# A change to a kernel

A Trainium2 kernel in raw Bass. Each change is traced through the code before it is run; then its result is given, and at the end why.

## The inputs

From the reference program:

~~~python
D_MODEL = 1024
BATCH = 1
SEQ = 512
DEPTH = 1
CHUNK = 64
Q_BLOCK = 128
N_BRANCH = 3
ATTN_HEADS = 8
ATTN_HEAD_DIM = 64
ATTN_WIDTH = ATTN_HEADS * ATTN_HEAD_DIM
POOL_WINDOWS = (2, 4, 8, 16)
POOL_GROUPS = 4
POOL_WIDTH = 512
POOL_GROUP_DIM = POOL_WIDTH // POOL_GROUPS
CONV_WIDTH = 512
CONV_K = 3
FFN_HIDDEN = -(-(8 * D_MODEL) // (3 * 256)) * 256
RMS_EPS = 1e-6
NEG_INF = -1e30
IN_SPLITS = (ATTN_WIDTH, ATTN_WIDTH, ATTN_WIDTH, ATTN_HEADS, POOL_WIDTH,
             CONV_WIDTH, CONV_WIDTH, CONV_WIDTH, N_BRANCH * D_MODEL)
IN_COLS = sum(IN_SPLITS)
IN_SPLIT_POINTS = tuple(int(p) for p in np.cumsum(IN_SPLITS)[:-1])
kernel_name = "hybrid_fox_pool_shortconv_gated_block"
_drawn_inputs = setup_inputs
def setup_inputs(seed: int = 0) -> dict:
    key = jax.random.key(seed)
    ks = jax.random.split(key, 18)
    f32 = jnp.float32
    def nrm(k, shape, fan_in):
        return jax.random.normal(k, shape, f32) * (fan_in ** -0.5)
    return {
        "x": jax.random.normal(ks[0], (BATCH, SEQ, D_MODEL), f32),
        "attn_norm": 1.0 + 0.05 * jax.random.normal(ks[1], (DEPTH, D_MODEL), f32),
        "w_in": nrm(ks[2], (DEPTH, D_MODEL, IN_COLS), D_MODEL),
        "b_forget": jax.random.uniform(ks[3], (DEPTH, ATTN_HEADS), f32, 1.0, 4.0),
        "b_gate": 0.1 * jax.random.normal(ks[4], (DEPTH, N_BRANCH * D_MODEL), f32),
        "w_proj_attn": nrm(ks[5], (DEPTH, ATTN_WIDTH, D_MODEL), ATTN_WIDTH),
        "pool_w": nrm(ks[6], (DEPTH, POOL_GROUPS, POOL_GROUP_DIM, POOL_GROUP_DIM), POOL_GROUP_DIM),
        "pool_scale": 1.0 + 0.1 * jax.random.normal(ks[7], (DEPTH, POOL_WIDTH), f32),
        "w_proj_pool": nrm(ks[8], (DEPTH, POOL_WIDTH, D_MODEL), POOL_WIDTH),
        "conv_w": nrm(ks[9], (DEPTH, CONV_K, CONV_WIDTH), CONV_K),
        "w_proj_conv": nrm(ks[10], (DEPTH, CONV_WIDTH, D_MODEL), CONV_WIDTH),
        "w_out": nrm(ks[11], (DEPTH, D_MODEL, D_MODEL), D_MODEL),
        "ffn_norm": 1.0 + 0.05 * jax.random.normal(ks[12], (DEPTH, D_MODEL), f32),
        "w_gate_up": nrm(ks[13], (DEPTH, D_MODEL, 2 * FFN_HIDDEN), D_MODEL),
        "w_down": nrm(ks[14], (DEPTH, FFN_HIDDEN, D_MODEL), FFN_HIDDEN),
        "final_norm": 1.0 + 0.05 * jax.random.normal(ks[15], (D_MODEL,), f32),
    }
def setup_inputs(seed=0):
    import zlib
    import numpy as np
    out = dict(_drawn_inputs(seed))
    spreads = {}
    factors = {}
    for name, (base, spread) in spreads.items():
        noise = np.random.default_rng([zlib.crc32(name.encode()), seed]).standard_normal(out[name].shape)
        drawn = base * np.exp(spread * noise) if base else spread * noise
        out[name] = __import__('jax').numpy.asarray(drawn.astype(out[name].dtype))
    for name, factor in factors.items():
        out[name] = (out[name] * factor).astype(out[name].dtype)
    return out
~~~

## The kernel

This version passes the check below. Parts that the changes do not touch are left out, as marked.

~~~python
from contextlib import ExitStack
import concourse.bass as bass
from concourse import mybir
ALU = mybir.AluOpType
ACT = mybir.ActivationFunctionType
F32 = mybir.dt.float32
F32R = mybir.dt.float32r
I32 = mybir.dt.int32
AX_X = mybir.AxisListType.X
P = 128
SLOTS = 3
UB = 8
EPS = 1e-6
NEG_INF = -1e30
STAGES = [("norm", 1, 0), ("front", 1, 9), ("pair", 4, 5), ("mix", 1, 6), ("rounds", 1, 90),
          ("out", 1, 8),
          ("ffn_first", 1, 2), ("ffn_head", 1, 6), ("turns", 1, 105),
          ("ffn_last", 1, 6), ("down", 1, 77)]
# ... lines 19 to 21 left out
LATER = ("out", "ffn_first", "ffn_head", "turns")
# ... lines 23 to 25 left out
LAST_STAGES = ("ffn_last", "down")
RAISED = {
    "free0": dict(front=1, pair=2, mix=1, out=2, ffn_first=1, ffn_head=1, ffn_last=1),
    "free1": dict(front=1, pair=2, mix=1, out=2, ffn_first=1, ffn_head=1, ffn_last=1),
    "free2": dict(front=1, pair=1, mix=1, out=2, ffn_head=1, ffn_last=1),
    "free3": dict(front=1, pair=5, mix=1, out=2, ffn_head=1, ffn_last=1),
    "free4": dict(front=2, pair=4, mix=2, out=2, ffn_head=1, ffn_last=1),
    "free5": dict(front=3, pair=4, mix=1, out=2, ffn_head=1, ffn_last=1),
    "free6": dict(front=2, pair=4, mix=1, out=2, ffn_first=1),
    "free7": dict(norm=1, front=2, pair=1, out=2),
    "full0": dict(norm=2, out=2, down=1), "full1": dict(norm=2, out=2),
    "full2": dict(norm=2, out=2, down=3),
    "full3": dict(norm=2, pair=5, out=1, down=1),
    "full4": dict(pair=4, out=2, down=2),
    "full5": dict(front=2, pair=4, out=2, down=1),
    "full6": dict(front=1, pair=4, out=2, ffn_first=1, down=2),
    "full7": dict(norm=1, front=1, pair=1, out=1),
# ... lines 43 to 52 stand in the diff
    first = 0
    for s, times, units in STAGES:
        if s == name:
            return first, units
        first += times * units
def count(what, stage, i, k):
    before = 0
    for s, times, _ in STAGES:
        if s == stage:
            return before + i * RAISED[what].get(s, 0) + k
        before += times * RAISED[what].get(s, 0)
# ... lines 64 to 74 left out
def hybrid_block(nc, x, attn_norm, w_in, b_forget, b_gate, w_proj_attn, pool_w, pool_scale,
# ... lines 76 to 78 left out
    S, D = x.shape
# ... lines 80 to 83 left out
    TB, DB, WB, FB = S // P, D // P, AW // P, FH // P
    POOL_WINDOWS = (2, 4, 8, 16)
    PAD = max(POOL_WINDOWS)
    SCALE = float(HD) ** -0.5
# ... lines 88 to 94 left out
    V_ATTN, V_FFN, V_GATE = 0, DB, 2 * DB
    V_SCALE = V_GATE + 3 * DB
    V_CONV = V_SCALE + WB
    N_VECS = V_CONV + conv_k * WB
    with ExitStack() as ctx:
        def sb(name, shape, dt=F32):
            return ctx.enter_context(nc.sbuf_tensor(name, shape, dt))
        def sem(name):
            return ctx.enter_context(nc.semaphore(name))
        operands = sb("operands", [P, (DB + FB) * 2 * S + S], F32R)
        big_y = sb("big_y", [P, DB * S])
# ... lines 106 to 108 left out
        big_x = sb("big_x", [P, DB * S])
# ... lines 110 to 130 left out
        x2_kept = nc.dram_tensor("x2_kept", [S, D], F32, kind="Internal").ap()
# ... lines 132 to 136 left out
        vecs = sb("vecs", [P, N_VECS])
# ... lines 138 to 141 left out
        stat = sb("stat", [P, 64])
# ... lines 143 to 151 left out
        H_HI, H_LO = opnd(0, DB)
# ... lines 153 to 168 left out
        PAIR, V_BANK = S // 2, 4
# ... lines 170 to 172 left out
        def half_rows(a):
            return slice(a * HD, (a + 1) * HD)
        def values(i, a, j):
            at = (2 * i + a) * S + j * P
            return sums_lo[:, at:at + P]
        def value_parts(t, low):
# ... lines 179 to 185 stand in the diff
        def value_rows(t):
            return banks[V_BANK + t][:].rearrange("p (i a c) -> p i a c", i=WB, c=HD)
        def pt_at(j):
            return PT_AT[j] + (P if j == TB - 1 else 0)
        def opd(at, index, n=S):
            return operands[:, bass.ds(at + index * S, n)]
# ... lines 192 to 203 left out
        def two(tile, step):
            return tile.rearrange("p (s c) -> p s c", c=TW)[:, 0:step + 1:step, :]
# ... lines 206 to 227 left out
        HALF = D // 2
# ... lines 229 to 248 left out
        TURNS_AT, TURN_SLOT = stage_of("turns")[0], stage_of("turns")[0] % SLOTS
# ... lines 250 to 273 left out
        def gate_bias(br, block):
            return vecs[:, V_GATE + br * DB + block:V_GATE + br * DB + block + 1]
# ... lines 276 to 281 left out
        F_LOW, F_COLS, F_ROWS = 32, 40, ((0, 0), (1, 0), (0, 2), (1, 2))
        vec_rows = work[0:N_VECS, PAD + 5 * S:PAD + 5 * S + P]
        pw_raw = big_y[:, 0:4 * P]
# ... lines 285 to 287 left out
        f_hi, f_lo = [big_y[r:r + H, F_AT:F_AT + S] for r in (0, F_LOW)]
        RSTD, DIAG = big_y[:, 0:S], big_y[:, S:2 * S]
# ... lines 290 to 294 left out
        NU = stage_of("down")[0]
        U_2, U_3, U_4 = NU + 2 * R, NU + 5 * R, NU + 6 * R
        AB, DB_, FB_, EB = (2, 3), (6, 7), (4, 5), (0, 1)
        SPARE, SPARE_AT = 2 * SLOTS, 2 * DB * S - D
# ... lines 299 to 304 left out
        SS_OUT, SS_DOWN, SS_LAST = 48, 56, 20
# ... lines 306 to 313 left out
        def tok(buf, t, c):
            return buf[:, t * D + c * HALF:t * D + (c + 1) * HALF]
        final_g = work[:, FG * S:FG * S + D]
        banks = [ctx.enter_context(nc.psum_tensor(f"bank{b}", [P, S], F32)) for b in range(8)]
        x_in = [sem(f"x_in{t}") for t in range(TB)]
# ... lines 319 to 330 left out
        full = [sem(f"full{b}") for b in range(8)]
        free = [sem(f"free{b}") for b in range(8)]
        op_hi, op_lo = sem("op_hi"), sem("op_lo")
        scalar_tile, vector_tile = sem("scalar_tile"), sem("vector_tile")
        row_max, exp_done, probs = sem("row_max"), sem("exp_done"), sem("probs")
        v_lo_part = sem("v_lo_part")
        vector_step = sem("vector_step")
        consts = sem("consts")
        pool_w_hi, pool_w_lo = sem("pool_w_hi"), sem("pool_w_lo")
        stored = sem("stored")
        x2_done, x2_square, x2_var = sem("x2_done"), sem("x2_square"), sem("x2_var")
        x2_rstd, out_left, out_right = sem("x2_rstd"), sem("out_left"), sem("out_right")
# ... lines 343 to 348 stand in the diff
        hid2_hi, hid2_lo = sem("hid2_hi"), sem("hid2_lo")
        hid3_hi, hid3_lo = sem("hid3_hi"), sem("hid3_lo")
        summed = sem("summed")
        added = sem("added")
        sums_done, sums_hi_done, sums_lo_done = sem("sums_done"), sem("sums_hi_done"), sem("sums_lo_done")
        weight_summed = sem("weight_summed")
        kept, posted, gates = sem("kept"), sem("posted"), sem("gates")
# ... lines 356 to 368 left out
        def wait_full(eng, b, stage, i, k):
            eng.wait_ge(full[b], count(f"full{b}", stage, i, k))
        def wait_unit(eng, stage, i, j):
            eng.wait_ge(used, unit(stage, i, j)[0] + 1)
        def wait_free(eng, b, stage, i, k):
            eng.wait_ge(free[b], count(f"free{b}", stage, i, k))
        block = ctx.enter_context(nc.Block())
        @block.sync
        def _(sp):
            def load(stage, i, j, halves, width=P):
# ... lines 379 to 384 left out
                elif stage == "ffn_last" and j < SLOTS:
                    v, part, sums = ((-2, F22, 3), (-1, F21, 4), (-1, F22, 4))[j]
                    v += len(TURNS)
                    sp.wait_ge(w_lo, turn_part(v, part) + 1)
                    sp.wait_ge(turn_summed, 4 * v + sums)
                    sp.sem_inc(loads_begun, 1)
                elif not (stage == "front" and n < SLOTS):
# ... lines 392 to 406 left out
            def load_x(t):
                sp.dma_start(big_x[:, t * D:(t + 1) * D], x[t * P:(t + 1) * P, :]
                             ).then_inc(x_in[t], 16)
            load_x(0)
            load_x(1)
            for src, at in ((attn_norm, V_ATTN), (ffn_norm, V_FFN), (b_gate, V_GATE),
# ... lines 413 to 427 left out
            wait_full(sp, 3, "norm", 0, 2)
# ... lines 429 to 554 left out
        def _(pool):
# ... lines 556 to 576 left out
            for n, (a, row) in enumerate(F_ROWS):
                r = (1 - a) * HD + row
                nc.gpsimd.tensor_tensor(stat[:, F_COLS + n:F_COLS + n + 1], ident[:, r:r + 1],
                                        ident[:, r + 1:r + 2], ALU.add).then_inc(f_consts, 1)
# ... lines 581 to 583 left out
            for t in range(TB):
                root(t, x1_var, x1_rstd)
            pool.wait_ge(f_rows, 4)
            pool.wait_ge(vector_tile, count("vector_tile", "front", 0, 2))
            for i in range(WB):
                if i > 0:
                    pool.wait_ge(full[6], count("full6", "pair", i - 1, 2))
                for a in range(2):
                    h, at = 2 * i + a, (1 - a) * HD
                    f_pair = big_y[h:h + F_LOW + 1:F_LOW, F_AT:F_AT + S]
# ... lines 594 to 604 left out
        def _(pe):
# ... lines 606 to 626 left out
            def whole(b, stage, i, j, k, hi, lo):
                s = unit_ready(stage, i, j)
                begin(b, stage, i, k)
                mm = product(b, s, [(c, c) for c in range(UB)], hi, lo, True, True)
                mm.then_inc(used, 1)
            pe.wait_ge(consts, 4)
# ... lines 633 to 639 stand in the diff
                tr = turn(t, k + 4)
                if t % 2:
                    tr.then_inc(full[k], 1)
            def value_block(k, tiles):
                j, n = k // 2, k % 2
                s = unit("front", 0, j)[1]
                w = slice(n * HALF, (n + 1) * HALF)
                for t in tiles:
# ... lines 648 to 651 left out
                    nc.tensor.matmul(to, op(H_HI + at, P), whi[:, s, w], start=k == 0, stop=False)
                    nc.tensor.matmul(to, op(H_HI + at, P), wlo[:, s, w], start=False, stop=False)
                    mm = nc.tensor.matmul(to, op(H_LO + at, P), whi[:, s, w], start=False,
# ... lines 655 to 659 left out
            def early_block(k):
# ... lines 661 to 665 left out
                for t in range(2):
                    if k == 0:
                        begin(V_BANK + t, "front", 0, 1)
                    nc.tensor.matmul(banks[V_BANK + t][:], op(H_HI + at[t], P), whi[:, s, w],
                                     start=k == 0, stop=False)
                pe.wait_ge(*((first_lo, 1) if k == 0 else (w_lo, n + 1)))
                for t in range(2):
                    nc.tensor.matmul(banks[V_BANK + t][:], op(H_HI + at[t], P), wlo[:, s, w],
                                     start=False, stop=False)
                pe.wait_ge(token_lo, k + 1)
                for t in range(2):
                    nc.tensor.matmul(banks[V_BANK + t][:], op(H_LO + at[t], P), whi[:, s, w],
                                     start=False, stop=False)
# ... lines 679 to 696 stand in the diff
                    turn_pair(t, k)
            value_block(5, (1,))
            for j in range(3):
                token_block(2 * j, 1)
                token_block(2 * j + 1, 1).then_inc(used, 1)
            unit_ready("front", 0, 3)
# ... lines 703 to 705 left out
            def pool_map(g):
# ... lines 707 to 715 left out
                nc.tensor.matmul(banks[b][:], op(PW_LO)[:, w], op(dh), start=False, stop=True
                                 ).then_inc(full[b], 1)
            def pool_in(g):
                b, use = POOL_IN[g]
                whole(b, "front", 0, VALUE_UNITS + g, use, H_HI, H_LO)
# ... lines 721 to 728 left out
            for k in range(DB):
                w = whi[:, s, k * P:(k + 1) * P]
                nc.tensor.matmul(banks[F_BANK][:], w, op(H_HI + k * S), start=(k == 0), stop=False)
                mm = nc.tensor.matmul(banks[F_BANK][:], w, op(H_LO + k * S), start=False,
# ... lines 733 to 736 left out
            for i in range(WB):
                whole(0, "pair", i, 0, 1, H_HI, H_LO)
                whole(1, "pair", i, 1, 1, H_HI, H_LO)
                s = unit_ready("pair", i, 2)
                begin(2, "pair", i, 1)
                product(2, s, [(c, c) for c in range(6)], H_HI, H_LO, True, False)
# ... lines 743 to 746 left out
                for a in range(2):
                    if a == 1:
                        product(2, s, [(6, 6)], H_HI, H_LO, False, False)
                    for b in range(TB):
# ... lines 751 to 755 left out
                        nc.tensor.matmul(dst, op(Q2[a] + b * P, P), op(K2[a], n),
                                         start=False, stop=True).then_inc(full[3 + b], 1)
                product(2, s, [(7, 7)], H_HI, H_LO, False, True
                        ).then_inc(used, 1)
                whole(0, "pair", i, 3, 2, H_HI, H_LO)
                def turn_probs(a):
                    pe.wait_ge(probs, count("probs", "pair", i, a + 1))
                    for j in range(TB):
                        begin(3 + j, "pair", i, 3 + a)
                        for b in range(j, TB):
                            at = a * L_COLS + L_AT[b] + j * P
                            tr = nc.tensor.transpose(banks[3 + j][:, b * P:(b + 1) * P],
                                                     big_y[:, at:at + P], ident[:])
                        tr.then_inc(full[3 + j], 1)
                s = unit_ready("pair", i, 4)
                begin(1, "pair", i, 2)
                product(1, s, [(c, c) for c in range(4)], H_HI, H_LO, True, False)
                turn_probs(0)
                product(1, s, [(c, c) for c in range(4, 6)], H_HI, H_LO, False, False)
                turn_probs(1)
                product(1, s, [(c, c) for c in range(6, 8)], H_HI, H_LO, False, True
                        ).then_inc(used, 1)
                for a, b, k in ((0, 7, 1), (1, 3, 5)):
# ... lines 779 to 789 left out
                    mm.then_inc(full[b], 1)
# ... lines 791 to 828 left out
            def project_part(r, j, m):
                br = ROUNDS[r][1]
                pe.wait_ge(w_lo, weight_part(r, j) + 1)
                if r == 0:
                    if m == 0:
                        pe.wait_ge(op_lo, count("op_lo", "pair", 3, 3))
                        wait_free(pe, YIELDS[0], "mix", 0, 1)
# ... lines 836 to 848 left out
            for r in range(len(ROUNDS)):
                a, b, d = TRIO[r % 2]
                if r == 0:
                    for x in (a, b, d):
                        wait_free(pe, x, "mix", 0, 1)
                elif r == 1:
                    wait_free(pe, a, "mix", 0, 2)
                    wait_free(pe, b, "mix", 0, 1)
                    wait_free(pe, d, "mix", 0, 1)
# ... lines 858 to 888 left out
            def turn_x1(c):
                for t in range(TB):
                    wait_free(pe, 4 * c + t, "out", 0, 1)
                for m in range(4 * c, 4 * c + 4):
                    for t in range(TB):
                        tr = nc.tensor.transpose(banks[m][:, t * P:(t + 1) * P],
                                                 big_x[:, t * D + m * P:t * D + (m + 1) * P],
                                                 ident[:])
                    tr.then_inc(full[m], 1)
            for j in range(8):
# ... lines 899 to 910 left out
                for t in range(TB):
# ... lines 912 to 917 left out
                    if n == 3 and t < TB - 1:
                        mm.then_inc(full[4 * c + t], 1)
# ... lines 920 to 938 left out
            pe.wait_ge(vector_tile, count("vector_tile", "ffn_first", 0, 1))
# ... lines 940 to 942 left out
            nc.tensor.matmul(banks[6][:], ones_r[:], diag_r[:, S:2 * S], start=False, stop=True
                             ).then_inc(full[6], 1)
# ... lines 945 to 985 left out
            for v in range(len(TURNS)):
                a, b, d = TRIO2[v % 2]
                if v == 0:
                    for x in (a, b):
                        wait_free(pe, x, "ffn_head", 0, 1)
                    wait_free(pe, d, "ffn_first", 0, 1)
                elif v == 1:
                    wait_free(pe, a, "out", 0, 2)
                    for x in (b, d):
                        wait_free(pe, x, "ffn_head", 0, 1)
# ... lines 996 to 1011 left out
            gate_up("ffn_last", 0, 0)
            pe.wait_ge(turn_gates, 2 * len(TURNS))
            pe.wait_ge(turn_posted, 4 * len(TURNS))
            for j in range(1, 3):
                gate_up("ffn_last", 0, j)
# ... lines 1017 to 1023 left out
            def both(pair, high, low, u, r, adds=None, onto=False, raises=1):
                pe.wait_ge(w_lo, u + 1)
                for m in range(2):
                    if r == 0 and not onto:
                        begin(pair[m], "down", 0, 1)
# ... lines 1029 to 1031 left out
                    if r == R - 1 and m == 0:
                        mm.then_inc(full[pair[m]], 1)
# ... lines 1034 to 1056 left out
            mm.then_inc(full[FB_[0]], 1)
# ... lines 1058 to 1060 left out
            mm.then_inc(full[FB_[1]], 1)
            pe.wait_ge(added, 14)
            for piece, b in zip(PIECES[TB - 1], LAST_BANKS):
# ... lines 1064 to 1066 left out
                mm.then_inc(full[b], 1)
        @block.scalar
        def _(act):
            def split_hi(stage, i, j):
# ... lines 1071 to 1074 left out
                elif stage == "ffn_last" and j < SLOTS:
                    act.wait_ge(used, turn_part(len(TURNS) - 1, (F1, F22, F4)[j]) + 1)
                elif not (stage == "front" and n < SLOTS):
                    act.wait_ge(used, n - SLOTS + 1)
                nc.scalar.copy(whi[:, s, :], raw[:, s, :]).then_inc(w_hi, 1)
            def operand_hi(dst, src, scale=1.0):
                nc.scalar.activation(dst, src, ACT.Copy, scale=scale).then_inc(op_hi, 1)
            def tile(dst, src, func, **kw):
                return nc.scalar.activation(dst, src, func, **kw).then_inc(scalar_tile, 1)
            nc.scalar.preload_act_table_set("natural_log_exp_and_others")
            def square(t):
                act.wait_ge(x_in[t], 16)
                tile(big_y[:, t * D:(t + 1) * D], big_x[:, t * D:(t + 1) * D], ACT.Square,
                     accum_out=stat[:, t:t + 1])
# ... lines 1089 to 1100 stand in the diff
            nc.scalar.copy(whi[:, 0, HALF:D], raw[:, 0, HALF:D]).then_inc(w_hi, 1)
            wait_free(act, 7, "norm", 0, 1)
            token_hi(0, 0)
            token_hi(1, 0)
            split_hi("front", 0, 1)
            for k in range(2, 6):
                token_hi(k, 0)
            split_hi("front", 0, 2)
            square(2)
            square(3)
# ... lines 1111 to 1116 left out
            def pool_out(g):
                b, _, filled = POOL_MAP[g]
                wait_full(act, b, "front", 0, filled)
                operand_hi(op(BR[1][0] + g * S), banks[b][:], vecs[:, V_SCALE + g:V_SCALE + g + 1])
            def diff_hi(g):
# ... lines 1122 to 1126 left out
                operand_hi(op(DF[g % 2][0]), diff)
            act.wait_ge(f_consts, 5)
            for n, at in enumerate(Q2 + K2):
                nc.scalar.activation(op(at), ones[:], ACT.Copy,
                                     scale=stat[:, F_COLS + n:F_COLS + n + 1]).then_inc(f_rows, 1)
# ... lines 1132 to 1136 left out
            for t in range(TB):
                nc.scalar.activation(value_parts(t, False), value_rows(t), ACT.Copy
# ... lines 1139 to 1156 left out
            tile(fe, banks[F_BANK][F_LOW:F_LOW + H, :], ACT.Copy)
            act.wait_ge(vector_tile, count("vector_tile", "front", 0, 1))
            tile(fe, fe, ACT.Exp, scale=-1.0)
# ... lines 1160 to 1164 left out
            for i in range(WB):
                wait_unit(act, "pair", i, 0)
                for a in range(2):
                    rows = half_rows(a)
                    nc.scalar.activation(op(QS[a], S, rows), banks[0][rows, :], ACT.Copy,
                                         scale=SCALE)
                    ins = nc.scalar.activation(op(Q2[a], S, rows), banks[0][rows, :], ACT.Copy,
                                               scale=SCALE)
# ... lines 1173 to 1175 left out
                for a in range(2):
                    ins = nc.scalar.activation(op(KK[a], S, half_rows(a)),
                                               banks[1][half_rows(a), :], ACT.Copy)
# ... lines 1179 to 1185 left out
                for a in range(2):
                    act.wait_ge(row_max, count("row_max", "pair", i, a + 1))
                    for b in range(TB):
                        lg = big_y[:, a * L_COLS + L_AT[b]:a * L_COLS + L_AT[b] + (b + 1) * P]
                        at = 4 * a + b
                        e = nc.scalar.activation(lg, lg, ACT.Exp, bias=stat[:, 16 + at:17 + at],
                                                 accum_out=stat[:, 24 + at:25 + at])
# ... lines 1193 to 1213 left out
                act.wait_ge(vector_tile, count("vector_tile", "pair", i, 1))
# ... lines 1215 to 1217 left out
            def gate(j, b, to, br, block):
                wait_unit(act, "mix", 0, j)
                nc.scalar.activation(wk(to), banks[b][:], ACT.Sigmoid, bias=gate_bias(br, block)
                                     ).then_inc(free[b], 1)
            def chunk_hi(c):
                act.wait_ge(sums_done, c + 1)
                for n in range(2):
                    nc.scalar.copy(sums_hi[:, (2 * c + n) * D:(2 * c + n + 1) * D],
                                   tail_32[:, n * D:(n + 1) * D]).then_inc(sums_hi_done, 1)
# ... lines 1227 to 1237 left out
            def sum_hi(r, j, c, done):
                act.wait_ge(weight_summed, 4 * r + done)
# ... lines 1240 to 1275 left out
            act.wait_ge(vector_tile, count("vector_tile", "pair", 3, 1))
# ... lines 1277 to 1324 left out
            def squares(stage, banks_of, junk, at, t, before):
# ... lines 1326 to 1328 left out
                tile(wk(junk), tok(big_x, t, c), ACT.Square,
                     accum_out=stat[:, at + t:at + t + 1])
# ... lines 1331 to 1369 left out
            for t in range(TB):
                ins = nc.scalar.activation(diag_r[:, S + t * P:S + (t + 1) * P], ident[:], ACT.Copy,
                                           scale=root_lo[:, t:t + 1])
# ... lines 1373 to 1375 left out
            wait_full(act, 6, "ffn_first", 0, 1)
# ... lines 1377 to 1381 left out
            wait_free(act, 0, "ffn_first", 0, 1)
            tile(wk(SG), wk(A1), ACT.Silu)
            split_hi("ffn_head", 0, 3)
            def high_again(kk):
# ... lines 1386 to 1388 left out
                else:
                    wait_unit(act, "ffn_head", 0, 1)
# ... lines 1391 to 1394 left out
            wait_free(act, 2, "ffn_head", 0, 1)
# ... lines 1396 to 1404 left out
            act.wait_ge(vector_step, count("vector_step", "ffn_head", 0, 1))
# ... lines 1406 to 1429 left out
            def right(at):
# ... lines 1431 to 1436 left out
            wait_free(act, 5, "ffn_head", 0, 1)
# ... lines 1438 to 1468 left out
            wait_free(act, 1, "ffn_head", 0, 1)
# ... lines 1470 to 1473 left out
            wait_free(act, 3, "ffn_last", 0, 1)
# ... lines 1475 to 1478 left out
            wait_free(act, 5, "ffn_last", 0, 1)
# ... lines 1480 to 1502 left out
            def left_square(t, adds):
                act.wait_ge(added, adds)
                act.wait_ge(scalar_tile, count("scalar_tile", "down", 0, t))
                tile(wk(JUNK), tok(big_x, t, 0), ACT.Square,
                     accum_out=stat[:, SS_DOWN + t:SS_DOWN + t + 1])
# ... lines 1508 to 1523 left out
            act.wait_ge(scalar_tile, count("scalar_tile", "down", 0, 4))
            def right_square(t):
# ... lines 1526 to 1529 left out
                nc.scalar.activation(wk(JUNK, hi - lo), tok(big_x, t, 1)[:, lo:hi], ACT.Square,
                                     accum_out=stat[:, SS_LAST + t:SS_LAST + t + 1]
                                     ).then_inc(x2_square, 1)
            def left_out(t):
                act.wait_ge(x2_rstd, t + 1)
                for lo, hi in PIECES[t]:
                    nc.scalar.activation(sent(t, 0)[:, lo:hi], tok(big_x, t, 0)[:, lo:hi],
                                         ACT.Copy, scale=stat[:, 12 + t:13 + t]
# ... lines 1538 to 1546 left out
            nc.scalar.activation(stat[:, SS_SUM:SS_SUM + 1],
                                 stat[:, SS_LAST + TB - 1:SS_LAST + TB], ACT.Identity,
                                 scale=1.0 / D, bias=stat[:, 15 + TB:16 + TB]).then_inc(last_part, 1)
# ... lines 1550 to 1553 left out
        def _(dve):
# ... lines 1555 to 1559 left out
            def leave():
                want = RAISED["vector_step"].get(where["stage"], 0)
                assert where["steps"] == want, (where, want)
            def step(ins):
                where["steps"] += 1
                ins.then_inc(vector_step, 1)
                dve.wait_ge(vector_step, count("vector_step", where["stage"], where["i"],
                                               where["steps"]))
# ... lines 1568 to 1572 left out
            def operand_lo(stage, i, k, hi, lo, src, scale=None, bank=None):
                dve.wait_ge(op_hi, count("op_hi", stage, i, k))
                if scale is None:
                    ins = nc.vector.tensor_tensor(lo, src, hi.bitcast(F32), ALU.subtract)
                else:
                    ins = nc.vector.scalar_tensor_tensor(out=lo, in0=src, scalar=scale,
# ... lines 1579 to 1581 left out
            enter("norm")
            dve.wait_ge(consts, 5)
            step(nc.vector.tensor_copy(recip16[:], steps16[:]))
            step(nc.vector.reciprocal(recip16[:], recip16[:]))
            for g, w in enumerate(POOL_WINDOWS):
                step(nc.vector.tensor_scalar(inv16[:, g, :], recip16[:], 1.0 / w, None, ALU.max))
            step(nc.vector.memset(cum[:, 0:PAD], 0.0))
            def mean_square(t):
                dve.wait_ge(scalar_tile, count("scalar_tile", "norm", 0, t + 1))
                nc.vector.tensor_scalar(stat[:, 4 + t:5 + t], stat[:, t:t + 1], 1.0 / D, EPS,
                                        ALU.mult, ALU.add).then_inc(x1_var, 1)
            def normed(t):
                dve.wait_ge(x1_rstd, t + 1)
                nc.vector.tensor_scalar(big_y[:, t * D:(t + 1) * D], big_x[:, t * D:(t + 1) * D],
                                        stat[:, 12 + t:13 + t], None, ALU.mult
# ... lines 1597 to 1603 stand in the diff
            def first_low(lo, hi, ready, done):
                dve.wait_ge(*ready)
# ... lines 1606 to 1626 stand in the diff
            first_low(HALF, D, (w_hi, unit("front", 0, 0)[0] + 1), w_lo)
            token_low(1, 0)
            split_lo("front", 0, 1)
            for k in range(2, 6):
                token_low(k, 0)
            split_lo("front", 0, 2)
            mean_square(2)
            normed(2)
            mean_square(3)
            token_low(6, 0)
            token_low(7, 0)
            normed(3)
# ... lines 1639 to 1649 left out
            def pool_diff(g):
# ... lines 1651 to 1654 left out
                step(nc.vector.tensor_tensor_scan(cum[:, PAD:], ones[:], banks[bank][:], 0.0,
                                                  ALU.mult, ALU.add))
                step(nc.vector.tensor_tensor(diff, cum[:, PAD:], cum[:, PAD - w:PAD + S - w],
                                             ALU.subtract))
                step(nc.vector.tensor_tensor(edge[:], diff[:, 0:PAD], inv16[:, g, :], ALU.mult))
                step(nc.vector.scalar_tensor_tensor(out=diff, in0=diff, scalar=1.0 / w,
# ... lines 1661 to 1666 left out
            def pool_lo(g, k):
                b = POOL_MAP[g][0]
                operand_lo("front", 0, k, op(BR[1][0] + g * S), op(BR[1][1] + g * S), banks[b][:],
                           vecs[:, V_SCALE + g:V_SCALE + g + 1], b)
# ... lines 1671 to 1692 left out
            nc.vector.scalar_tensor_tensor(out=fz, in0=banks[F_BANK][0:H, :], scalar=bias_f[:, 0:1],
                                           in1=fe, op0=ALU.add, op1=ALU.add
                                           ).then_inc(free[F_BANK], 1)
            wait_free(dve, F_BANK, "front", 0, F_USE)
            nc.vector.scalar_tensor_tensor(out=fe, in0=fz, scalar=-1.0, in1=fz, op0=ALU.mult,
                                           op1=ALU.max).then_inc(vector_tile, 1)
# ... lines 1699 to 1702 left out
            step(nc.vector.scalar_tensor_tensor(out=fz, in0=fz, scalar=0.0, in1=fe, op0=ALU.min,
                                                op1=ALU.subtract))
            step(nc.vector.tensor_tensor_scan(fe, ones[0:H, :], fz, 0.0, ALU.mult, ALU.add))
            step(nc.vector.tensor_copy(f_hi.bitcast(F32R), fe))
            nc.vector.tensor_tensor(f_lo.bitcast(F32R), fe, f_hi, ALU.subtract
                                    ).then_inc(vector_tile, 1)
            pool_lo(3, 8)
            dve.wait_ge(f_rows, 4)
            for a in range(2):
                for half in PT[a]:
                    zeros = op(half + PT_AT[TB - 1], P).bitcast(F32)
                    step(nc.vector.memset(zeros, 0.0))
            for i in range(WB):
                enter("pair", i)
                dve.wait_ge(op_hi, count("op_hi", "pair", i, 1))
                for a in range(2):
                    rows = half_rows(a)
                    ins = nc.vector.scalar_tensor_tensor(
# ... lines 1721 to 1725 left out
                for a in range(2):
                    rows = half_rows(a)
                    ins = nc.vector.tensor_tensor(op(K2[a], S, rows), banks[1][rows, :],
# ... lines 1729 to 1731 left out
                for a in range(2):
                    lg = big_y[:, a * L_COLS:(a + 1) * L_COLS]
                    for b in range(TB):
                        n = (b + 1) * P
                        wait_full(dve, 3 + b, "pair", i, a + 1)
                        nc.vector.tensor_tensor(lg[:, L_AT[b]:L_AT[b] + n], banks[3 + b][:, 0:n],
                                                mask[:, S - n:S], ALU.add).then_inc(free[3 + b], 1)
# ... lines 1739 to 1771 left out
                for a, b, k in ((0, 7, 1), (1, 3, 5)):
                    rows = half_rows(a)
                    dve.wait_ge(v_lo_part, count("v_lo_part", "pair", i, a + 1))
                    nc.vector.tensor_tensor(wk(PV, S, rows), banks[b][rows, :], wk(PV_LO, S, rows),
                                            ALU.add).then_inc(free[b], 1)
# ... lines 1777 to 1791 left out
                nc.vector.tensor_tensor(wk(CY), wk(CY), wk(CB), ALU.mult
                                        ).then_inc(vector_tile, 1)
# ... lines 1794 to 1796 left out
            def chunk_whole(c):
# ... lines 1798 to 1802 left out
                for n in range(2):
                    ins = nc.vector.tensor_tensor(
# ... lines 1805 to 1807 left out
            def chunk_sums(c):
                tile = tail_32[:, 0:2 * D].rearrange("p (k q c) -> p k q c", k=2, c=TOK)
                q = [tile[:, :, j, :] for j in range(4)]
                ins = nc.vector.tensor_tensor(q[3], q[3], q[1], ALU.subtract)
# ... lines 1812 to 1825 left out
            def sum_weights(r):
# ... lines 1827 to 1838 left out
                nc.vector.tensor_tensor(b12, b12, b22, ALU.add).then_inc(weight_summed, 1)
# ... lines 1840 to 1852 left out
            def first_merge(m, j, banks_of):
                wait_unit(dve, "mix", 0, j)
                for br, (b, k) in enumerate(banks_of):
                    wait_free(dve, (0, 1, 2, 5)[2 * m + br], "mix", 0, 1)
                    nc.vector.tensor_tensor(wk(ACC + m) if br == 0 else wk(2 * m + 1), banks[b][:],
                                            wk(2 * m + br), ALU.mult).then_inc(free[b], 1)
                for b, k in banks_of:
                    wait_free(dve, b, "mix", 0, k)
# ... lines 1861 to 2010 left out
            ins.then_inc(vector_tile, 1)
# ... lines 2012 to 2015 left out
            def first_sum(r):
# ... lines 2017 to 2019 left out
                nc.vector.tensor_tensor(chain(r), down_raw(r, 0), down_raw(r, 1),
                                        ALU.add).then_inc(summed, 1)
# ... lines 2022 to 2030 left out
            def gate_times_up(stage, k, slot):
                dve.wait_ge(scalar_tile, count("scalar_tile", stage, 0, k))
                wait_free(dve, 1 if stage == "ffn_first" else 3, stage, 0, 1)
# ... lines 2034 to 2079 left out
            wait_free(dve, 6, "ffn_first", 0, 1)
# ... lines 2081 to 2120 left out
            def turn_sums(v):
# ... lines 2122 to 2127 left out
                nc.vector.tensor_tensor(turn_sum(1), b11, b12, ALU.add).then_inc(turn_summed, 1)
                nc.vector.tensor_tensor(b12, b12, b22, ALU.add).then_inc(turn_summed, 1)
# ... lines 2130 to 2201 left out
            wait_free(dve, 1, "ffn_head", 0, 1)
# ... lines 2203 to 2225 left out
            def second_sums(r):
# ... lines 2227 to 2230 left out
                nc.vector.tensor_tensor(b12, b12, b22, ALU.add).then_inc(summed, 1)
                nc.vector.tensor_tensor(chain(r), chain(r), b22, ALU.add).then_inc(summed, 1)
# ... lines 2233 to 2252 left out
            def bank_done(b, k, u):
                if b in (AB[0], DB_[0], FB_[0], EB[0]):
                    wait_full(dve, b, "down", 0, k)
# ... lines 2256 to 2324 left out
            def x2_piece(t, piece):
# ... lines 2326 to 2329 left out
                else:
                    wait_full(dve, b, "down", 0, {0: 1, 2: 2}.get(t, 3 if piece == 0 else 1))
# ... lines 2332 to 2334 left out
                nc.vector.tensor_tensor(x2, banks[b][:, lo:hi], x2, ALU.add).then_inc(x2_done, 1)
            def left_gain(t):
                nc.vector.tensor_tensor(tok(big_x, t, 0), tok(big_x, t, 0), final_g[:, 0:HALF],
                                        ALU.mult).then_inc(vector_tile, 1)
# ... lines 2339 to 2356 left out
            dve.wait_ge(scalar_tile, count("scalar_tile", "down", 0, 4))
# ... lines 2358 to 2373 left out
            wait_full(dve, FB_[1], "down", 0, 1)
# ... lines 2375 to 2409 left out
~~~

## The check

Each version is built for the chip and then run in the instruction-level simulator with its race detector on. The run must end, and the outputs must be finite and agree with the reference within bounds. A version can fail by a data race, a semaphore race, a deadlock, NaN or inf, wrong values, a read of memory that it has not written, or a refusal by the build. The simulator fills memory that was never written with NaN and refuses most reads of bytes that still belong to an earlier tile. The race detector takes semaphore waits and drains, with what follows from them, as order. Queue order serves between TensorE's matmuls and transposes, except in the row-tile case below; on another engine it does not order a compute instruction's write after an earlier compute instruction's read, whatever the distance. It also counts as data races, when nothing orders them, two engines on one PSUM bank and 32-partition quadrant, reads included; two matmuls from different row tiles of one tiling mode into one bank and quadrant; and two Pool instructions in which different Q7 cores both read or both write the same 16 partitions, the cores being counted from each operand's start partition. A wait on an engine's compute instruction covers its earlier compute instructions. Most reads of SBUF or PSUM bytes last written under another tensor's name are refused, padding included.

## Change 1, to the kernel above

~~~diff
--- before.py
+++ after.py
@@ -43,10 +43,10 @@
     "op_hi": dict(norm=16, front=8, pair=14, rounds=8, out=8),
     "op_lo": dict(front=4, pair=3, rounds=8),
     "scalar_tile": dict(norm=4, front=3, out=8, ffn_first=1, ffn_head=1, down=4),
-    "vector_tile": dict(norm=4, front=2, pair=1, ffn_first=1, down=4),
+    "vector_tile": dict(norm=2, front=2, pair=1, ffn_first=1, down=4),
     "row_max": dict(pair=2), "exp_done": dict(pair=2), "probs": dict(pair=2),
     "v_lo_part": dict(pair=2),
-    "vector_step": dict(norm=9, front=23, pair=13, mix=6, ffn_first=3, ffn_head=5, turns=7, ffn_last=4,
+    "vector_step": dict(norm=11, front=23, pair=13, mix=6, ffn_first=3, ffn_head=5, turns=7, ffn_last=4,
                         down=3),
 }
 def stage_of(name):
@@ -179,7 +179,9 @@
             first, step = (2 * t + 1, 7) if low else (2 * t, 9)
             return sums_lo[:].rearrange("p (i x c) -> p i x c", i=WB, c=HD)[
                 :, :, first:first + step + 1:step, :]
-        def turned(k):
+        def turned(k, pair):
+            if pair == 0 and k in (4, 5):
+                return banks[k + 2][:, 0:PAIR]
             return banks[k % 4][:, k // 4 * PAIR:(k // 4 + 1) * PAIR]
         def pair_op(at, k, pair):
             return op(at + k * S + pair * PAIR, PAIR)
@@ -343,6 +345,8 @@
         power, last_left, last_part = sem("power"), sem("last_left"), sem("last_part")
         x1_var, x1_rstd, first_in = sem("x1_var"), sem("x1_rstd"), sem("first_in")
         first_hi, first_lo = sem("first_hi"), sem("first_lo")
+        left_normed, right_normed, right_turned = (sem("left_normed"), sem("right_normed"),
+                                                   sem("right_turned"))
         root_parts, diag_lo = sem("root_parts"), sem("diag_lo")
         norm_var, norm_rstd = sem("norm_var"), sem("norm_rstd")
         hid_sums, hid_hi, hid_lo = sem("hid_sums"), sem("hid_hi"), sem("hid_lo")
@@ -633,7 +637,7 @@
             for n in range(WARM):
                 nc.tensor.transpose(banks[7][:, VECS_AT:S], ident[:], ident[:])
             def turn(t, k):
-                return nc.tensor.transpose(turned(k)[:, t % 2 * P:(t % 2 + 1) * P],
+                return nc.tensor.transpose(turned(k, t // 2)[:, t % 2 * P:(t % 2 + 1) * P],
                                            big_y[:, t * D + k * P:t * D + (k + 1) * P], ident[:])
             def turn_pair(t, k):
                 turn(t, k)
@@ -679,18 +683,25 @@
             pe.wait_ge(const_in, 16 * 6)
             nc.tensor.transpose(banks[7][:, VECS_AT:VECS_AT + N_VECS], vec_rows,
                                 ident[0:N_VECS, 0:N_VECS]).then_inc(full[7], 1)
-            pe.wait_ge(vector_tile, 1)
-            for k in range(4):
-                turn_pair(0, k)
-            pe.wait_ge(vector_tile, 2)
-            for k in range(4):
-                turn_pair(1, k)
+            for t in range(2):
+                pe.wait_ge(left_normed, t + 1)
+                for k in range(4):
+                    tr = turn(t, k)
+                    if t == 1 and k < 2:
+                        tr.then_inc(full[k], 1)
+                pe.wait_ge(right_normed, t + 1)
+                for k in (6, 7, 4, 5):
+                    tr = turn(t, k)
+                    if t == 1 and k > 5:
+                        tr.then_inc(full[k - 4], 1)
+                    elif t == 1:
+                        tr.then_inc(right_turned, 1)
             for k in range(5):
                 early_block(k)
             pe.wait_ge(token_lo, 6)
             value_block(5, (0,))
             for t in range(2, TB):
-                pe.wait_ge(vector_tile, t + 1)
+                pe.wait_ge(vector_tile, t - 1)
                 for k in range(4):
                     if t == 2:
                         pe.wait_ge(token_lo, k + 5)
@@ -1089,12 +1100,18 @@
             def token_hi(k, pair):
                 if k < 4:
                     wait_full(act, k, "norm", 0, pair + 1)
+                elif pair == 0 and k < 6:
+                    act.wait_ge(right_turned, k - 3)
                 else:
                     act.wait_ge(token_lo, DB * pair + k - 3)
-                operand_hi(pair_op(H_HI, k, pair), turned(k), vecs[:, V_ATTN + k:V_ATTN + k + 1])
-            square(0)
-            act.wait_ge(x_in[1], 16)
-            tile(big_y[:, D:D + HALF], big_x[:, D:D + HALF], ACT.Square, accum_out=stat[:, 1:2])
+                operand_hi(pair_op(H_HI, k, pair), turned(k, pair), vecs[:, V_ATTN + k:V_ATTN + k + 1])
+            for t in range(2):
+                act.wait_ge(x_in[t], 16)
+                tile(tok(big_y, t, 0), tok(big_x, t, 0), ACT.Square, accum_out=stat[:, t:t + 1])
+            act.wait_ge(x1_rstd, 1)
+            act.wait_ge(scalar_tile, count("scalar_tile", "norm", 0, 1))
+            nc.scalar.activation(tok(big_y, 0, 0), tok(big_x, 0, 0), ACT.Copy,
+                                 scale=stat[:, 12:13]).then_inc(left_normed, 1)
             act.wait_ge(first_in, 16)
             nc.scalar.copy(whi[:, 0, 0:HALF], raw[:, 0, 0:HALF]).then_inc(first_hi, 1)
             act.wait_ge(landed[0], 32)
@@ -1597,7 +1614,7 @@
                                         ).then_inc(vector_tile, 1)
             def token_low(k, pair):
                 dve.wait_ge(op_hi, DB * pair + k + 1)
-                nc.vector.scalar_tensor_tensor(out=pair_op(H_LO, k, pair), in0=turned(k),
+                nc.vector.scalar_tensor_tensor(out=pair_op(H_LO, k, pair), in0=turned(k, pair),
                                                scalar=vecs[:, V_ATTN + k:V_ATTN + k + 1],
                                                in1=pair_op(H_HI, k, pair).bitcast(F32),
                                                op0=ALU.mult, op1=ALU.subtract).then_inc(token_lo, 1)
@@ -1606,21 +1623,31 @@
                 nc.vector.tensor_tensor(wlo[:, 0, lo:hi], raw[:, 0, lo:hi],
                                         whi[:, 0, lo:hi].bitcast(F32), ALU.subtract
                                         ).then_inc(done, 1)
-            mean_square(0)
-            right, sum_right, part = tok(big_x, 1, 1), stat[:, 30:31], stat[:, 31:32]
-            dve.wait_ge(x_in[1], 16)
-            step(nc.vector.scalar_tensor_tensor(out=tok(big_y, 1, 1), in0=right, scalar=1.0,
-                                                in1=right, op0=ALU.mult, op1=ALU.mult,
-                                                accum_out=sum_right))
-            step(nc.vector.tensor_scalar(part, sum_right, 1.0 / D, EPS, ALU.mult, ALU.add))
-            dve.wait_ge(scalar_tile, count("scalar_tile", "norm", 0, 2))
-            nc.vector.scalar_tensor_tensor(out=stat[:, 5:6], in0=stat[:, 1:2], scalar=1.0 / D,
-                                           in1=part, op0=ALU.mult, op1=ALU.add).then_inc(x1_var, 1)
-            normed(0)
+            def half_squares(t):
+                right = tok(big_x, t, 1)
+                sum_right, part = stat[:, 30 + 2 * t:31 + 2 * t], stat[:, 31 + 2 * t:32 + 2 * t]
+                dve.wait_ge(x_in[t], 16)
+                step(nc.vector.scalar_tensor_tensor(out=tok(big_y, t, 1), in0=right, scalar=1.0,
+                                                    in1=right, op0=ALU.mult, op1=ALU.mult,
+                                                    accum_out=sum_right))
+                step(nc.vector.tensor_scalar(part, sum_right, 1.0 / D, EPS, ALU.mult, ALU.add))
+                dve.wait_ge(scalar_tile, count("scalar_tile", "norm", 0, t + 1))
+                nc.vector.scalar_tensor_tensor(out=stat[:, 4 + t:5 + t], in0=stat[:, t:t + 1],
+                                               scalar=1.0 / D, in1=part, op0=ALU.mult, op1=ALU.add
+                                               ).then_inc(x1_var, 1)
+            def half_normed(t, c, done):
+                dve.wait_ge(x1_rstd, t + 1)
+                nc.vector.tensor_scalar(tok(big_y, t, c), tok(big_x, t, c), stat[:, 12 + t:13 + t],
+                                        None, ALU.mult).then_inc(done, 1)
+            half_squares(0)
+            half_squares(1)
+            half_normed(0, 1, right_normed)
             wait_full(dve, 7, "norm", 0, 1)
             nc.vector.tensor_copy(vecs[:], banks[7][:, VECS_AT:VECS_AT + N_VECS]
                                   ).then_inc(free[7], 1)
-            normed(1)
+            dve.wait_ge(left_normed, 1)
+            half_normed(1, 0, left_normed)
+            half_normed(1, 1, right_normed)
             wait_free(dve, 7, "norm", 0, 1)
             first_low(0, HALF, (first_hi, 1), first_lo)
             token_low(0, 0)
~~~

### Trace

1. The diff in order.
- `RAISED`: `vector_tile` norm 4 to 2, `vector_step` norm 9 to 11.
- `turned(k, pair)`: for pair 0, k 4 and 5 move to `banks[6]` and `banks[7]`, columns 0:256.
- New semaphores `left_normed`, `right_normed`, `right_turned`.
- PE: `turn` passes `t // 2`. The first-pair transposes wait per half row and go in the order 0..3, then 6, 7, 4, 5. The later wait becomes `t - 1`.
- ACT: `token_hi` waits on `right_turned` for k 4 and 5. Squares cover left halves of tiles 0 and 1. ACT scales the left half of tile 0.
- DVE: `half_squares(0)` and `half_squares(1)` use `stat` columns 30..33. `half_normed` covers the other three half tiles. `token_low` passes `pair`.

2. Do the counts match? `vector_step` in norm has two steps on `recip16`, four on `inv16`, one memset on `cum`, and two in each of two `half_squares`: 2+4+1+4 = 11, equal to the table. `vector_tile` in norm is raised by `normed(2)` and `normed(3)` only, which makes 2. PE waits for 1 at t=2 and 2 at t=3, which matches. `scalar_tile` has two half squares plus `square(2)` and `square(3)`, so 4. `x1_var` gets 1, 2 from `half_squares` and 3, 4 from `mean_square`. All agree.

3. Do the `full` counts hold? Norm wants 2 each on banks 0 to 3. In pair 0, at t=1, k=0 raises `full[0]`, k=1 `full[1]`, k=6 `full[2]` and k=7 `full[3]`. Pair 1 raises each once more through `turn_pair`. Bank 2 holds k=2 and k=6, and PE matmuls complete in order, so the raise at k=6 covers both. Banks 0 and 1 hold only k=0 and k=1 in pair 0. The totals are 2.

4. Can the start deadlock? ACT squares the left halves of tiles 0 and 1, then waits `x1_rstd` 1. That needs Pool's `root(0)`, which follows `x1_var` 1. DVE reaches `x1_var` 1 after `scalar_tile` 1, which precedes ACT's wait. `half_squares(1)` needs `scalar_tile` 2, also before it. DVE's `left_normed` wait for 1 is met by ACT. PE then sees `left_normed` 1, `right_normed` 1, `left_normed` 2, `right_normed` 2. No cycle appears in the printed lines; the body of `root` is left out.

5. Can different increments meet a `left_normed` wait? The first comes from ACT, the second from DVE after `dve.wait_ge(left_normed, 1)`. Their order is fixed. Both `right_normed` increments are on DVE. `right_turned` is raised by PE alone, k=4 to 1 and k=5 to 2, and `token_hi` waits `k - 3`, which is 1 and 2.

6. Are the half-tile writes ordered? ACT's Copy overwrites `tok(big_y, 0, 0)`, where its own Square wrote junk; it waits `scalar_tile` 1 first. DVE's `half_normed(0, 1)` overwrites the right-half squares, whose `step` waits passed. For tile 1, left: ACT's Square raised `scalar_tile` 2, which `half_squares(1)` waited for before DVE writes there. The scale column `stat[:, 12:13]` is covered by `x1_rstd`. These close. Columns 32 and 33 are written and read in `half_squares`; other users of them are in left-out lines.

7. Do ACT and DVE meet in a bank during the tokens? `token_hi(4, 0)` reads bank 6 while `token_low(0..3, 0)` read banks 0 to 3. `token_low(4, 0)` waits `op_hi` 5, after `token_hi(4, 0)`. `token_hi(6, 0)` waits `token_lo` 3, so `token_low(2, 0)` is done with bank 2; k=7 waits 4. For pair 1 the old waits stand, and PE's `token_lo` waits of k + 5 cover the old readers of banks 0 to 3.

8. Bank 7 next. The warm-up writes `banks[7][:, VECS_AT:S]` with a 128-wide transpose, so `VECS_AT` is 384 and the vectors lie in columns 384 upward. The new k=5 area is columns 0:256. No byte is shared, but it is one bank over all four quadrants. The Trainium skill's PSUM page says that a TensorE write and a VectorE read of one bank and quadrant collide even at disjoint columns. The check counts that as a data race.

9. Who reads bank 7 then? DVE, in order: `half_normed(0, 1, right_normed)`, `wait_full(dve, 7, "norm", 0, 1)`, `tensor_copy(vecs[:], banks[7][...]).then_inc(free[7], 1)`. So `right_normed` becomes 1 before the vector copy is issued.

10. What does PE wait for before writing bank 7 at t=0, k=5? PE transposes `vec_rows` and raises `full[7]`, waits `left_normed` 1, does k 0..3, waits `right_normed` 1, then does k 6, 7, 4, 5. `left_normed` 1 comes from ACT's scaling, which follows `x1_rstd` 1 and `scalar_tile` 1 and knows nothing of the copy. `right_normed` 1 is raised by the DVE instruction ahead of the copy. A wait on an engine's compute instruction covers its earlier compute instructions, not later ones.

11. Does `free[7]` close it? In the printed changed PE block no wait on `free[7]` stands between the vector transpose and k=5. ACT waits it before `token_hi(0, 0)` and DVE waits it before `first_low`; neither gates this transpose. At t=1 the write is safe, since `left_normed` 2 follows the copy and DVE's completion of it. At t=0 nothing orders PE's write against DVE's read. The old code put only banks 0 to 3 there, so it needed no such wait.

12. Could the three transposes 6, 7, 4 delay k=5 enough? Distance on PE is not order with DVE; only a semaphore would be, and there is none.

13. Bank 6 in pair 0: the first transpose there is k=4 at t=0, with no earlier printed user in norm. Later value matmuls for banks 6 and 7 come after `pe.wait_ge(token_lo, 6)`, which covers the readers of k=4 and k=5. That closes.

14. The remaining new work has matching counts and orders. The t=0, k=5 transpose into bank 7 is unordered with DVE's read of `vecs` from bank 7, independent of values. The forecast is a data race on that PSUM bank, met early in the norm stage.

Verdict before the run: it fails with a data race (chance of passing: 5 in 100).

### Result

The version failed with a data race.

~~~text
PsumBankConflict: PSUM bank conflict (core 0): PE WRITE(bank7) and the earlier DVE READ(bank7) both use PSUM bank 7, partitions 0-31, and nothing orders them: the earlier instruction is DVE instruction #15 and engine PE is only synchronized with DVE instructions through #14.
Prior Instruction I-7761 : DVE TensorCopy wait:S[full7]>=1 out=[dt.float32@vecs_set:[[56, 128], [1, 56]]] in=[dt.float32@bank7_set+384:[[512, 128], [1, 56]]]  update:S[free7]++1
Current Instruction I-832 :  PE Matmult out=[dt.float32@bank7_set:[[512, 128], [1, 128]]] in=[dt.float32@ident_set:[[128, 128], [1, 128]], dt.float32@big_y_set+640:[[4096, 128], [1, 128]]] start_tensor_calc=True stop_tensor_calc=True is_transpose=True tile_size=(128, 128) tile_position=(0, 0) 
~~~

## Trying a fix

Steps 9 to 11 found this fault. The DVE read in the message, I-7761, is the `vecs` copy that raises `free[7]`; PE's I-832 is the first transpose of k=5, reading `big_y` at 640. DVE is known through #14, the copy is #15. PE needs `free[7]` there.

~~~diff
--- before.py
+++ after.py
@@ -692,4 +692,6 @@
                 pe.wait_ge(right_normed, t + 1)
                 for k in (6, 7, 4, 5):
+                    if k == 5:
+                        wait_free(pe, 7, "norm", 0, 1)
                     tr = turn(t, k)
                     if t == 1 and k > 5:
~~~

The wait covers DVE's copy, so both k=5 transposes are ordered after the bank 7 read. The copy needs `full[7]`, raised by PE earlier, and `half_normed(0, 1, right_normed)`, which needs nothing later from PE, so no cycle appears. No count changes, since norm raises `free[7]` once. Bank 6 has no such reader. The remaining risk is a fault hidden behind this one, for instance another user of `stat` columns 32 and 33 in left-out lines. Chance of passing: 88 in 100.

The patched version passed the check.

The pass confirms that the order of k=5 at t=0 after DVE's copy was what was missing and that the added wait makes no cycle; the patched version was not run on a chip. It cures the fault. At t=1 the wait is already met and adds nothing. Another place is DVE: with the copy moved ahead of `half_normed(0, 1, right_normed)`, the existing `right_normed` wait would cover it.

## Why change 1 failed

The deciding rule stands in the check and on the Trainium skill's PSUM page: two engines may not use one bank and quadrant together, even at disjoint columns. Before the change pair 0 stayed in banks 0 to 3, and the value matmuls reach bank 7 only behind `token_lo` waits, which follow the copy. That page says that such an overlap mostly corrupts the read, so a chip could get wrong `vecs`; whether the two meet in time there is not known.

The trace in hindsight. The forecast was right, and steps 9 to 11 decided it. The counts of step 2 hold when recounted: `vector_step` 2+4+1+4 = 11 and `vector_tile` 2. Step 4 left the body of `root` open, and step 6 other users of `stat` columns 32 and 33. The pass of the patched version shows no fault from either in the check, nor from the bank 6 writes of step 13. It does not settle them for the chip.

To carry over. When a change moves a matmul or transpose output into another PSUM bank, list every other engine's reads and writes of any columns of that bank in the quadrants written. For each one that comes earlier, check that the new writer waits on its own increment, or on one ordered after it, not only on one raised by an instruction before it.
